# A change to a kernel

A Trainium2 kernel in raw Bass for eight cores. Each change is traced through the code before it is run; then its result is given, and at the end why.

## The inputs

From the reference program:

~~~python
D_MODEL = 1024
BATCH = 8
SEQ = 2048
DEPTH = 2
NORM_EPS = 1e-6
FFN_HALF = 0.5
D_FF = 2816
A_HEAD_DIM = 64
A_WIDTH = D_MODEL // 2
A_HEADS = A_WIDTH // A_HEAD_DIM
W_LORA = 64
A_LORA = 64
G_LORA = 128
GN_EPS = 64e-5
A_PROJ = 3 * A_WIDTH + W_LORA + A_LORA + G_LORA
A_SPLITS = (A_WIDTH, 2 * A_WIDTH, 3 * A_WIDTH, 3 * A_WIDTH + W_LORA,
            3 * A_WIDTH + W_LORA + A_LORA)
B_WIDTH = D_MODEL // 2
B_BLOCKS = 8
B_BLOCK_DIM = B_WIDTH // B_BLOCKS
CONV_WIDTH = 4
LRU_C = 8.0
IN_PROJ = A_PROJ + 2 * B_WIDTH
C_HEAD_DIM = 64
C_HEADS = D_MODEL // C_HEAD_DIM
C_WIDTH = C_HEADS * C_HEAD_DIM
Q_BLOCK = 128
def setup_inputs(seed: int = 0) -> dict:
    key = jax.random.key(seed)
    keys = iter(jax.random.split(key, 64))
    f32 = jnp.float32
    def nrm(shape, scale):
        return scale * jax.random.normal(next(keys), shape, f32)
    def gain(n):
        return 1.0 + nrm((n,), 0.05)
    def ffn_params(prefix, d):
        d[prefix + "_pre_g"] = gain(D_MODEL)
        d[prefix + "_post_g"] = gain(D_MODEL)
        d[prefix + "_w_in"] = nrm((D_MODEL, 2 * D_FF), D_MODEL ** -0.5)
        d[prefix + "_w_out"] = nrm((D_FF, D_MODEL), D_FF ** -0.5)
    d = {"x": nrm((BATCH, SEQ, D_MODEL), 1.0)}
    ffn_params("l0_ffn1", d)
    d["l0_mix_pre_g"] = gain(D_MODEL)
    d["l0_mix_post_g"] = gain(D_MODEL)
    d["l0_w_in"] = nrm((D_MODEL, IN_PROJ), D_MODEL ** -0.5)
    d["l0_mu"] = jax.random.uniform(next(keys), (A_PROJ,), f32, 0.0, 1.0)
    d["l0_w0"] = jnp.linspace(-6.0, -1.0, A_WIDTH, dtype=f32) + nrm((A_WIDTH,), 0.1)
    d["l0_w2"] = nrm((W_LORA, A_WIDTH), 0.1)
    d["l0_a0"] = nrm((A_WIDTH,), 0.1)
    d["l0_a2"] = nrm((A_LORA, A_WIDTH), A_LORA ** -0.5)
    d["l0_g2"] = nrm((G_LORA, A_WIDTH), G_LORA ** -0.5)
    d["l0_k_k"] = 0.85 + nrm((A_WIDTH,), 0.02)
    d["l0_k_a"] = 1.0 + nrm((A_WIDTH,), 0.02)
    d["l0_r_k"] = nrm((A_HEADS, A_HEAD_DIM), 0.1)
    d["l0_lnx_g"] = gain(A_WIDTH)
    d["l0_lnx_b"] = nrm((A_WIDTH,), 0.02)
    d["l0_conv_w"] = nrm((CONV_WIDTH, B_WIDTH), CONV_WIDTH ** -0.5)
    d["l0_conv_b"] = nrm((B_WIDTH,), 0.02)
    d["l0_gate_a_w"] = nrm((B_BLOCKS, B_BLOCK_DIM, B_BLOCK_DIM), B_BLOCK_DIM ** -0.5)
    d["l0_gate_a_b"] = nrm((B_WIDTH,), 0.02)
    d["l0_gate_x_w"] = nrm((B_BLOCKS, B_BLOCK_DIM, B_BLOCK_DIM), B_BLOCK_DIM ** -0.5)
    d["l0_gate_x_b"] = nrm((B_WIDTH,), 0.02)
    a_pow = jax.random.uniform(next(keys), (B_WIDTH,), f32, 0.9, 0.999) ** (1.0 / LRU_C)
    d["l0_lambda"] = jnp.log(a_pow) - jnp.log1p(-a_pow)
    d["l0_w_out"] = nrm((A_WIDTH + B_WIDTH, D_MODEL), (A_WIDTH + B_WIDTH) ** -0.5)
    ffn_params("l0_ffn2", d)
    ffn_params("l1_ffn1", d)
    d["l1_mix_pre_g"] = gain(D_MODEL)
    d["l1_mix_post_g"] = gain(D_MODEL)
    d["l1_w_qkv"] = nrm((D_MODEL, 3 * C_WIDTH), D_MODEL ** -0.5)
    d["l1_w_out"] = nrm((C_WIDTH, D_MODEL), C_WIDTH ** -0.5)
    ffn_params("l1_ffn2", d)
    return d
~~~

## The kernel

This version passes the check below. Parts that the changes do not touch are left out, as marked.

~~~python
import math
from contextlib import ExitStack
import numpy as np
import concourse.bass as bass
import concourse.mybir as mybir
from concourse.bass_utils import run_bass_kernel_spmd
F32 = mybir.dt.float32
BF16 = mybir.dt.bfloat16
AF = mybir.ActivationFunctionType
ALU = mybir.AluOpType
AX = mybir.AxisListType
SEQ = 2048
DM = 1024
DFF = 2816
NJ = 22
NORM_EPS = 1e-6
GN_EPS = 64e-5
NEG_EXP_HALF = -0.6065306597126334
N_CORES = 8
HS = (slice(0, 64), slice(64, 128))
class Sig:
    def __init__(self, name, sem, known):
        self.name, self.sem, self.known = name, sem, known
        self.n, self.at = 0, {}
    def inc(self, key, by=1):
        self.n += by
        self.at[key] = self.n
        return self.sem, by
    def __call__(self, key):
        return self.sem, (1 if self.known is None else self.known[key])
class Sigs:
    def __init__(self, nc, es, known):
        self.nc, self.es, self.known, self.all = nc, es, known, {}
    def __call__(self, name):
        if name not in self.all:
            sem = self.es.enter_context(self.nc.semaphore("s_" + name))
            self.all[name] = Sig(name, sem, None if self.known is None else self.known[name])
        return self.all[name]
class Eng:
    def __init__(self, e):
        self.e, self.past = e, {}
    def wait_ge(self, sem, value):
        if self.past.get(sem.name, 0) < value:
            self.past[sem.name] = value
            self.e.wait_ge(sem, value)
class Background:
    def __init__(self, out):
        self.out, self.q = out, []
    def add(self, chain, period=2):
        self.q.append([chain, period, period])
    def step(self, item):
        for st in item[0]:
            if st is None:
                return
            self.out.append(st)
        self.q.remove(item)
    def tick(self):
        for item in list(self.q):
            item[2] -= 1
            if item[2] <= 0:
                item[2] = item[1]
                self.step(item)
    def drain(self):
        while self.q:
            for item in list(self.q):
                self.step(item)
def ffn_order(k, ffns):
    out = []
    bg = Background(out)
    jobs = [2 * f + b for f in ffns for b in range(2)]
    def pre(ji):
        for sb in range(2):
            n = k.norm("ht", (ji, sb))
            yield ("sq", n, "x", (ji, sb))
            yield None
            yield ("stat", n)
            yield None
            yield ("std", n)
            yield None
            yield ("ht", n, ji, sb, 0)
            yield None
            yield ("ht", n, ji, sb, 1)
    def post(ji):
        for sb in range(2):
            n = k.norm("post", (("f", ji, sb), 7))
            yield ("sq", n, "y", (ji, sb))
            yield None
            yield ("stat", n)
            yield None
            yield ("std", n)
            yield None
            for d2 in range(4):
                if d2 > 0:
                    yield None
                yield ("post", n, ji, sb, d2)
# ... lines 96 to 115 left out
def up_index(ji, g, jj, sb):
    return ((ji * 2 + g) * 11 + jj) * 2 + sb
def down_index(ji, g, dc, sb):
    return ((ji * 2 + g) * 8 + dc) * 2 + sb
def act_square(k, n, src):
    if n >= 2:
        k.act.wait_ge(*k.s("stat")(n - 2))
    k.nc.scalar.activation(out=k.SQ[n % 2][:, :, :], in_=src, func=AF.Square).then_inc(*k.s("sq").inc(n))
def pe_stat(k, n):
    k.pe.wait_ge(*k.s("sq")(n))
    if n >= 2:
        k.pe.wait_ge(*k.s("std")(n - 2))
    for kc in range(8):
        mm = k.nc.tensor.matmul(k.PS[6 + n % 2][:, :], lhsT=k.ones_m[:, :], rhs=k.SQ[n % 2][:, kc, :],
                                start=(kc == 0), stop=(kc == 7))
    mm.then_inc(*k.s("stat").inc(n))
def act_std(k, n):
    k.act.wait_ge(*k.s("stat")(n))
    if n >= 2:
        k.act.wait_ge(*k.s(k.RSTD_USE[n - 2][0])(k.RSTD_USE[n - 2][1]))
    k.nc.scalar.activation(out=k.RSTD[n % 2][:, :], in_=k.PS[6 + n % 2][:, :], func=AF.Ln,
                           bias=k.eps[:, 0:1]).then_inc(*k.s("std").inc(n))
    k.act.wait_ge(*k.s("std")(n))
    k.nc.scalar.activation(out=k.RSTD[n % 2][:, :], in_=k.RSTD[n % 2][:, :], func=AF.Exp,
                           scale=-0.5).then_inc(*k.s("rstd").inc(n))
def pool_ffn(k, order):
    for st in order:
# ... lines 143 to 159 left out
    pe, mm = k.pe, k.nc.tensor.matmul
    for st in order:
# ... lines 162 to 198 left out
    for st in order:
# ... lines 200 to 228 left out
def dve_ffn(k, order):
    dve, nc = k.dve, k.nc
    for st in order:
# ... lines 232 to 263 left out
        elif st[0] == "post":
# ... lines 265 to 269 left out
            dve_post(k, n, k.YT, slice(sb * 512, (sb + 1) * 512), tok, k.GPOST[ji // 2], d2, ("f", ji, sb),
                     k.s("xadd"), (ji, sb, d2))
def dve_post(k, n, yt, cols, tok, gi, d2, key, done, done_key):
    for dc in (2 * d2, 2 * d2 + 1):
        v = k.nc.vector.scalar_tensor_tensor(
            out=yt[:, dc, cols], in0=yt[:, dc, cols], scalar=k.gains[:, gi, dc:dc + 1],
            in1=k.RSTD[n % 2][:, :], op0=ALU.mult, op1=ALU.mult)
        v.then_inc(*k.s("post").inc((key, dc)))
    for dc in (2 * d2, 2 * d2 + 1):
        k.dve.wait_ge(*k.s("post")((key, dc)))
        v = k.nc.vector.tensor_tensor(out=k.XT[:, dc, tok:tok + 512], in0=k.XT[:, dc, tok:tok + 512],
                                      in1=yt[:, dc, cols], op=ALU.add)
    v.then_inc(*done.inc(done_key))
LRU_STEPS = ((("xb0", 0), -0.10), (("xb0", 1), -0.10), (("xb0", 2), -0.10), (("xb0", 3), -0.10),
# ... lines 284 to 303 left out
    for st, tb, c in out:
        if st in ("px", "pg", "lo"):
# ... lines 306 to 312 left out
def sp_spill(k):
    for tb in range(4):
        cols = slice(tb * 512, (tb + 1) * 512)
        for d2 in range(4):
            k.sp.wait_ge(*k.s("xadd")((tb // 2, tb % 2, d2)))
            for kc in (2 * d2, 2 * d2 + 1):
                k.nc.sync.dma_start(out=k.spill[:, kc, cols], in_=k.XT[:, kc, cols]
                                    ).then_inc(*k.s(f"spill{tb}").inc("all", 16))
def sp_lru(k):
    nc = k.nc
    nc.sync.dma_start(out=k.PL, in_=k.D["l0_pl"][:, :].rearrange("p (c n) -> p c n", c=4)).then_inc(*k.s("pl").inc(0, 16))
    nc.sync.dma_start(out=k.PH[:, :, :], in_=k.D["l0_ph"][:, :].rearrange("p (h n) -> p h n", h=4)
                      ).then_inc(*k.s("ph").inc(0, 16))
    nc.sync.dma_start(out=k.MUL[:, :], in_=k.D["l0_mul"][:, :]).then_inc(*k.s("mul").inc(0, 16))
    nc.sync.dma_start(out=k.LNG[:, :, :], in_=k.D["l0_lnx"][:, :].rearrange("p (n c) -> p n c", n=2)
                      ).then_inc(*k.s("lnx").inc(0, 16))
    nc.sync.wait_ge(*k.s("lnx")(0))
# ... lines 330 to 350 left out
    for hp in range(3):
        nc.gpsimd.dma_start(out=k.WH[hp], in_=k.D["l0_w_hp"][hp].rearrange("p (kc n) -> p kc n", kc=8)
                            ).then_inc(*k.s(f"wh{hp}").inc(0, 16))
    for st, tb, c in order:
# ... lines 355 to 372 left out
    pe, mm = k.pe, k.nc.tensor.matmul
    def to_bank(key):
        b, emptied = k.LFILL[key]
        if emptied is not None:
            pe.wait_ge(*k.s(emptied[0])(emptied[1]))
        return k.PS[b]
    for st, tb, c in order:
        tok = slice(tb * 512, (tb + 1) * 512)
        if st == "stat":
            pe_stat(k, c)
        elif st in ("px", "pg"):
# ... lines 384 to 406 left out
def act_lru(k, order):
    act, f, oa, ov = k.act, k.nc.scalar.activation, k.s("oa"), k.s("ov")
    for st, tb, c in order:
        lp, la, lv, lg = (k.s(f"{x}{c % 4}") for x in ("lp", "la", "lv", "lg"))
        t = k.L[c % 4]
        bank = lambda name: k.PS[k.LFILL[(name, tb, c)][0]][:, :]
# ... lines 413 to 457 left out
        elif st == "fin":
            tok = slice(tb * 512, (tb + 1) * 512)
            act.wait_ge(*ov((tb, c, "st")))
            if c == 0:
                f(out=k.TWAL[64:128, tok], in_=k.MXL[0][64:128, :], func=AF.Copy)
                f(out=k.TWAL[0:64, tok], in_=k.MXL[0][0:64, :], func=AF.Tanh).then_inc(*oa.inc((tb, c, "fin")))
            else:
                f(out=k.SGL[:, tok], in_=k.MXL[1], func=AF.Sigmoid).then_inc(*oa.inc((tb, c, "fin")))
        elif st == "a":
            act.wait_ge(*la((tb, "R")))
# ... lines 468 to 472 left out
def dve_lru(k, order):
    dve, v, oa, ov = k.dve, k.nc.vector, k.s("oa"), k.s("ov")
    for st, tb, c in order:
# ... lines 476 to 511 left out
        elif st == "lo":
# ... lines 513 to 518 left out
            v.scalar_tensor_tensor(out=k.MXL[c][:, 0:1], in0=bank[:, 0:1], scalar=om, in1=last, op0=ALU.mult,
                                   op1=ALU.add).then_inc(*ov.inc((tb, c, "c0")))
            v.scalar_tensor_tensor(out=k.MXL[c][:, 1:512], in0=bank[:, 1:512], scalar=om, in1=tm[:, 0:511], op0=ALU.mult,
                                   op1=ALU.add).then_inc(*ov.inc((tb, c, "st")))
            dve.wait_ge(*ov((tb, c, "c0")))
            v.tensor_copy(out=last, in_=tm[:, 511:512]).then_inc(*ov.inc((tb, c, "cl")))
        elif st == "sq":
# ... lines 526 to 544 left out
def dve_const(k):
# ... lines 546 to 554 left out
    v.memset(k.BLK[0:64, 0:64], 1.0)
    v.memset(k.BLK[64:128, 64:128], 1.0).then_inc(*ov.inc("blk"))
    dve.wait_ge(*ov("blk"))
    v.tensor_scalar(out=k.BLKM[:, :], in0=k.BLK[:, :], scalar1=1.0 / 64, scalar2=None, op0=ALU.mult)
    for hp in range(4):
# ... lines 560 to 562 left out
    for hp in range(4):
# ... lines 564 to 572 left out
    bg = Background(out)
    def chain(tb):
        n = k.norm("post", (("o", m, tb), 7))
        yield ("sq", n, tb)
        yield None
        yield ("stat", n)
        yield None
        yield ("std", n)
        yield None
        for d2 in range(4):
            if d2 > 0:
                yield None
            yield ("post", n, tb, d2)
# ... lines 586 to 593 left out
def pe_outproj(k, m, order):
    pe, mm = k.pe, k.nc.tensor.matmul
    for st in order:
        if st[0] == "stat":
            pe_stat(k, st[1])
        elif st[0] == "proj":
# ... lines 600 to 604 left out
            for kc in range(8):
                v = mm(k.PS[4 + i % 2][:, :], lhsT=k.WO[:, kc, dc * 128:(dc + 1) * 128],
                       rhs=k.OT[:, kc, tb * 512:(tb + 1) * 512], start=(kc == 0), stop=(kc == 7))
            v.then_inc(*k.s("oproj").inc(i))
def act_outproj(k, m, order):
    act = k.act
    for st in order:
# ... lines 612 to 617 left out
        elif st[0] == "proj":
            _, tb, dc = st
            i = (m * 4 + tb) * 8 + dc
            act.wait_ge(*k.s("oproj")(i))
            if tb >= 2:
                act.wait_ge(*k.s("oadd")((m, tb - 2, dc // 2)))
            k.nc.scalar.activation(out=k.YTO[tb % 2][:, dc, :], in_=k.PS[4 + i % 2][:, :],
                                   func=AF.Copy).then_inc(*k.s("oy").inc(i))
def dve_outproj(k, m, order):
    for st in order:
        if st[0] == "post":
            _, n, tb, d2 = st
            k.dve.wait_ge(*k.s("rstd")(n))
            if m == 0:
                k.dve.wait_ge(*k.s(f"xback{tb}")("all"))
            dve_post(k, n, k.YTO[tb % 2], slice(0, 512), tb * 512, k.GMIX[m] + 1, d2, ("o", m, tb),
                     k.s("oadd"), (m, tb, d2))
AUNITS = [(g, hp, kt) for g in range(4) for hp in range(8) for kt in range(4 * g + 3, -1, -1)]
AFIRST = {(g, hp): AUNITS.index((g, hp, 4 * g + 3)) for g in range(4) for hp in range(8)}
ALAST = {(g, hp): AUNITS.index((g, hp, 0)) for g in range(4) for hp in range(8)}
def mixer1_order(k):
    out = []
    bg = Background(out)
    def norm(what, g, use):
        k.AN_USE.append(use)
        n = len(k.AN_USE) - 1
        return n, [("asq", n, what, g), None, ("astat", n), None, ("arstd", n, g), None]
    def pre(g):
        n, steps = norm("x", g, ("aht", g))
        yield from steps
        for half in range(2):
            yield ("aht", n, g, half)
            yield None
        for blk in range(4):
            for tp in range(2):
                yield ("pv", g, blk, tp)
                if tp == 1:
                    yield ("ldw", wq_index(g, blk, 0) + 3)
                yield None
            for hp in (2 * blk, 2 * blk + 1):
                yield ("pk", g, hp)
                yield None
                yield ("pq", g, hp)
                yield ("ldw", wq_index(g, blk, 1 + hp % 2) + 3)
                yield None
    def post(g):
        for dc in range(8):
            yield ("oproj", g, dc)
            yield ("ldwo", g * 8 + dc + 3)
            yield None
        n, steps = norm("y", g, ("apost", (g, 7)))
        yield from steps
        for d2 in range(4):
            yield ("apost", n, g, d2)
            yield None
    out.extend([("ldw", 0), ("ldw", 1), ("ldw", 2), ("ldwo", 0), ("ldwo", 1), ("ldwo", 2)])
    def after_first(rest):
        yield from rest
        yield from pre(1)
    first = pre(0)
    while not (out[-1][0] == "ldw" and out[-2] == ("pq", 0, 1)):
        st = next(first)
        if st is not None:
            out.append(st)
    out.extend([("kv", 0, 0), ("kv", 0, 1), ("qk", 0)])
    for i in range(len(AUNITS) + 2):
        if i + 1 < len(AUNITS):
            g, hp, kt = AUNITS[i + 1]
            if hp == 0 and kt == 4 * g + 3:
                bg.drain()
            out.append(("qk", i + 1))
        if i < len(AUNITS):
            g, hp, kt = AUNITS[i]
            if hp == 0 and kt == 4 * g + 3:
                if g < 3:
                    bg.add(pre(g + 1) if g > 0 else after_first(first), 1 if g < 2 else 2)
            out.append(("e", i))
        if i >= 2:
            out.append(("av", i - 2))
            g, hp, kt = AUNITS[i - 2]
            if kt == 0:
                out.append(("otev", g, hp))
                if hp == 7 and g < 3:
                    bg.add(post(g), 1 if g == 0 else 2)
                g2, hp2 = (g, hp + 2) if hp < 6 else (g + 1, hp - 6)
                if g2 < 4:
                    if hp2 < 2 and ("pq", g2, 7) not in out:
                        bg.drain()
# ... lines 706 to 719 left out
    for st in out:
        if st[0] in ("pv", "pk", "pq", "oproj", "astat"):
            k.SHARED_BANK[st] = emptied
            emptied = ("arms", st[1]) if st[0] == "astat" else ("aoprojev" if st[0] == "oproj" else st[0] + "ev", st[1:])
    return out
def wq_index(g, blk, r):
    return g * 12 + 3 * blk + r
def aunit(i):
    g, hp, kt = AUNITS[i]
    d = kt - 4 * g
    return g, hp, kt, d, max(d, 0) * 128
def sp_mixer1(k, order):
    sp, nc = k.sp, k.nc
    for st in order:
        if st[0] == "pk":
            _, g, hp = st
            i = g * 8 + hp
            sp.wait_ge(*k.s("pkev")((g, hp)))
            nc.sync.dma_start(out=k.kdram[hp, :, g * 512:(g + 1) * 512], in_=k.KST[i % 4][:, :]
                              ).then_inc(*k.s(f"kst{i % 4}").inc(i, 16))
        elif st[0] == "pv":
            _, g, blk, tp = st
            i = (g * 4 + blk) * 2 + tp
            sp.wait_ge(*k.s("pvev")((g, blk, tp)))
            for tt in range(2):
                nc.sync.dma_start(out=k.vdram[2 * blk:2 * blk + 2, :, 4 * g + 2 * tp + tt, :].rearrange("h p c -> p h c"),
                                  in_=k.VST[i % 4][:, tt, :].rearrange("p (h c) -> p h c", h=2)
                                  ).then_inc(*k.s(f"vst{i % 4}").inc(i, 16))
        elif st[0] == "kv":
            _, g, hp = st
            slot, j = hp % 2, g * 8 + hp
            if j >= 2:
                sp.wait_ge(*k.s("av")(ALAST[((j - 2) // 8, (j - 2) % 8)]))
            sp.wait_ge(*k.s(f"kst{j % 4}")(j))
            for tp in range(2):
                i = (g * 4 + hp // 2) * 2 + tp
                sp.wait_ge(*k.s(f"vst{i % 4}")(i))
            nc.sync.dma_start(out=k.KB[slot][:, 0:(g + 1) * 512], in_=k.kdram[hp, :, 0:(g + 1) * 512]
                              ).then_inc(*k.s(f"kld{slot}").inc(j, 16))
            nc.sync.dma_start(out=k.VB[slot][:, 0:4 * g + 4, :], in_=k.vdram[hp, :, 0:4 * g + 4, :]
                              ).then_inc(*k.s(f"vld{slot}").inc(j, 16))
def pool_mixer1(k, order):
    pool, nc = k.pool, k.nc
    pool.wait_ge(*k.s("zb")(0))
    nc.gpsimd.affine_select(out=k.NEGM[:, :], in_=k.ZB[:, :], pattern=[[1, 128]], compare_op=ALU.is_gt, fill=-30000.0,
                            base=0, channel_multiplier=-1).then_inc(*k.s("negm").inc(0))
    for st in order:
        if st[0] == "ldw" and st[1] < 48:
            n = st[1]
            (g, b), r = divmod((n - 3) // 3, 4), n % 3
            if n >= 3:
                pool.wait_ge(*(k.s("pv")((g, b, 1)) if r == 0 else k.s("pq")((g, 2 * b + r - 1))))
            b = n // 3 % 4
            src = k.wv_d[b] if r == 0 else k.wqk_d[2 * b + r - 1]
            nc.gpsimd.dma_start(out=k.WQ[n % 3][:, :, :], in_=src.rearrange("p (kc c) -> p kc c", kc=8)
                                ).then_inc(*k.s(f"wq{n % 3}").inc(n, 16))
        elif st[0] == "ldwo" and st[1] < 32:
            n = st[1]
            if n >= 3:
                pool.wait_ge(*k.s("aoproj")(((n - 3) // 8, (n - 3) % 8)))
            nc.gpsimd.dma_start(out=k.WOS[n % 3][:, :, :], in_=k.wo1_d[n % 8].rearrange("p (kc c) -> p kc c", kc=8)
                                ).then_inc(*k.s(f"wos{n % 3}").inc(n, 16))
        elif st[0] == "asq" and st[1] not in (0, 7):
            _, n, what, g = st
            pool.wait_ge(*k.s("astat")(n - 1))
            if what == "y":
                pool.wait_ge(*k.s("aoprojev")((g, 7)))
            src = k.XT[:, :, g * 512:(g + 1) * 512] if what == "x" else k.YT1[:, :, :]
            for kc in range(8):
                v = nc.gpsimd.tensor_tensor(out=k.ASQ[:, kc, :], in0=src[:, kc, :], in1=src[:, kc, :], op=ALU.mult)
            v.then_inc(*k.s("asqp").inc(n))
def pe_mixer1(k, order):
    pe, mm = k.pe, k.nc.tensor.matmul
    bank = k.P8[:, 7, :]
    for st in order:
        kind = st[0]
        if kind in ("pv", "pk", "pq", "oproj", "astat"):
            if k.SHARED_BANK[st] is not None:
                pe.wait_ge(*k.s(k.SHARED_BANK[st][0])(k.SHARED_BANK[st][1]))
        if kind == "astat":
            n = st[1]
            pe.wait_ge(*k.s("asqa" if n in (0, 7) else "asqp")(n))
            for kc in range(8):
                m = mm(bank, lhsT=k.ones_m[:, :], rhs=k.ASQ[:, kc, :], start=(kc == 0), stop=(kc == 7))
            m.then_inc(*k.s("astat").inc(n))
        elif kind == "pv":
            _, g, blk, tp = st
            n = wq_index(g, blk, 0)
            pe.wait_ge(*k.s(f"wq{n % 3}")(n))
            pe.wait_ge(*k.s("aht")(g))
            for tt in range(2):
                tok = (2 * tp + tt) * 128
                for kc in range(8):
                    m = mm(bank[:, tt * 256:(tt + 1) * 256], lhsT=k.HTQ[:, kc, tok:tok + 128], rhs=k.WQ[n % 3][:, kc, :],
                           start=(kc == 0), stop=(kc == 7))
            m.then_inc(*k.s("pv").inc(st[1:]))
        elif kind in ("pk", "pq"):
            _, g, hp = st
            n = wq_index(g, hp // 2, 1 + hp % 2)
            c0 = 0 if kind == "pq" else 128
            pe.wait_ge(*k.s(f"wq{n % 3}")(n))
            for kc in range(8):
                m = mm(bank, lhsT=k.WQ[n % 3][:, kc, c0:c0 + 128], rhs=k.HTQ[:, kc, :], start=(kc == 0), stop=(kc == 7))
            m.then_inc(*k.s(kind).inc(st[1:]))
        elif kind == "oproj":
            _, g, dc = st
            n = g * 8 + dc
            pe.wait_ge(*k.s(f"wos{n % 3}")(n))
            pe.wait_ge(*k.s("otev")((g, 7)))
            for kc in range(8):
                m = mm(bank, lhsT=k.WOS[n % 3][:, kc, :], rhs=k.OTQ[g % 2][:, kc, :], start=(kc == 0), stop=(kc == 7))
            m.then_inc(*k.s("aoproj").inc(st[1:]))
        elif kind == "qk":
            i = st[1]
            g, hp, kt, d, c0 = aunit(i)
            z = 2 * (i % 3)
            pe.wait_ge(*k.s(f"kld{hp % 2}")(g * 8 + hp))
# ... lines 837 to 864 left out
        elif kind == "av":
# ... lines 866 to 869 left out
            if d == 3:
                if j > 0:
                    pe.wait_ge(*k.s("otev")(((j - 1) // 8, (j - 1) % 8)))
                mm(k.P8[:, 6, :], lhsT=k.zeros[:, 0:128], rhs=k.ones_bf[:, :], start=True, stop=True)
            pe.wait_ge(*k.s("att")(i))
            for h in range(2):
                m = mm(k.P8[HS[h], 6, c0:512], lhsT=k.VB[hp % 2][:, kt, HS[h]], rhs=k.ATT[i % 3][:, h, c0:512],
                       start=False, stop=True, skip_group_check=True)
            m.then_inc(*k.s("av").inc(i))
def act_mixer1(k, order):
    act, f = k.act, k.nc.scalar.activation
    for st in order:
        kind = st[0]
        if kind == "asq" and st[1] in (0, 7):
            _, n, what, g = st
            if n > 0:
                act.wait_ge(*k.s("astat")(n - 1))
            if what == "y":
                act.wait_ge(*k.s("aoprojev")((g, 7)))
            f(out=k.ASQ[:, :, :], in_=k.XT[:, :, g * 512:(g + 1) * 512] if what == "x" else k.YT1[:, :, :],
              func=AF.Square).then_inc(*k.s("asqa").inc(n))
        elif kind == "arstd":
            n = st[1]
            act.wait_ge(*k.s("astat")(n))
            if n >= 2:
                act.wait_ge(*k.s(k.AN_USE[n - 2][0])(k.AN_USE[n - 2][1]))
            f(out=k.ARSTD[n % 2][:, :], in_=k.P8[:, 7, :], func=AF.Ln, bias=k.eps[:, 0:1]).then_inc(*k.s("arms").inc(n))
            act.wait_ge(*k.s("arms")(n))
            f(out=k.ARSTD[n % 2][:, :], in_=k.ARSTD[n % 2][:, :], func=AF.Exp, scale=-0.5).then_inc(*k.s("arstd").inc(n))
# ... lines 899 to 924 left out
def sums_later(i):
    g, hp, kt, d, c0 = aunit(i)
    return d != 3 and kt != 0
def dve_mixer1(k, order):
# ... lines 929 to 932 left out
    bank = k.P8[:, 7, :]
    for st in order:
        kind = st[0]
        if kind == "aht":
            _, n, g, half = st
            dve.wait_ge(*k.s("arstd")(n))
            if g > 0:
                dve.wait_ge(*k.s("pq")((g - 1, 7)))
            for kc in range(4 * half, 4 * half + 4):
                m = v.scalar_tensor_tensor(out=k.HTQ[:, kc, :], in0=k.XT[:, kc, g * 512:(g + 1) * 512],
                                           scalar=k.gains[:, k.GMIX[1], kc:kc + 1], in1=k.ARSTD[n % 2][:, :],
                                           op0=ALU.mult, op1=ALU.mult)
            if half == 1:
                m.then_inc(*k.s("aht").inc(g))
        elif kind == "pv":
            _, g, blk, tp = st
            i = (g * 4 + blk) * 2 + tp
            dve.wait_ge(*k.s("pv")(st[1:]))
            if i >= 4:
                dve.wait_ge(*k.s(f"vst{i % 4}")(i - 4))
            v.tensor_copy(out=k.VST[i % 4][:, :, :], in_=bank.rearrange("p (a b) -> p a b", a=2)
                          ).then_inc(*k.s("pvev").inc(st[1:]))
        elif kind == "pk":
            _, g, hp = st
            i = g * 8 + hp
            dve.wait_ge(*k.s("pk")(st[1:]))
            if i >= 4:
                dve.wait_ge(*k.s(f"kst{i % 4}")(i - 4))
            v.tensor_copy(out=k.KST[i % 4][:, :], in_=bank).then_inc(*k.s("pkev").inc(st[1:]))
        elif kind == "pq":
            _, g, hp = st
            dve.wait_ge(*k.s("pq")(st[1:]))
            if g >= 2:
                dve.wait_ge(*k.s("qk")(ALAST[(g - 2, hp)]))
            v.tensor_scalar(out=k.QT[g % 2][:, hp, :], in0=bank, scalar1=0.125, scalar2=None,
                            op0=ALU.mult).then_inc(*k.s("pqev").inc(st[1:]))
        elif kind == "otev":
            _, g, hp = st
            dve.wait_ge(*k.s("av")(ALAST[(g, hp)]))
            if g >= 2:
                dve.wait_ge(*k.s("aoproj")((g - 2, 7)))
            v.tensor_copy(out=k.OTQ[g % 2][:, hp, :], in_=k.P8[:, 6, :]).then_inc(*k.s("otev").inc((g, hp)))
        elif kind == "oproj":
            _, g, dc = st
            dve.wait_ge(*k.s("aoproj")(st[1:]))
            if g > 0:
                dve.wait_ge(*k.s("aadd")((g - 1, dc // 2)))
            v.tensor_copy(out=k.YT1[:, dc, :], in_=bank).then_inc(*k.s("aoprojev").inc(st[1:]))
# ... lines 981 to 992 left out
        elif kind == "acc" and sums_later(st[1]):
# ... lines 994 to 1004 left out
            if d >= 0:
                v.tensor_copy(out=k.ACC[:, :, c0:c1], in_=sp[:, :, c0:c1]).then_inc(*k.s("acc").inc((i, "new")))
            dve.wait_ge(*k.s("acc")((i, "new") if d >= 0 else i))
            dve.wait_ge(*k.s("tri")(i - 1))
            v.tensor_copy(out=k.ACCB[i % 2][:, :, c0:512], in_=k.ACC[:, :, c0:512]).then_inc(*k.s("accb").inc(i))
def home_attn(k, t):
    k.KB = [t("KB", [128, SEQ], BF16) for _ in range(2)]
    k.VB = [t("VB", [128, 16, 128], BF16) for _ in range(2)]
    k.KST = [t("KST", [128, 512], BF16) for _ in range(4)]
    k.VST = [t("VST", [128, 2, 256], BF16) for _ in range(4)]
    k.QT = [t("QT", [128, 8, 512], BF16) for _ in range(2)]
    k.HTQ = t("HTQ", [128, 8, 512], BF16)
    k.OTQ = [t("OTQ", [128, 8, 512], BF16) for _ in range(2)]
    k.WQ = [t("WQ", [128, 8, 256], BF16) for _ in range(3)]
    k.WOS = [t("WOS", [128, 8, 128], BF16) for _ in range(3)]
    k.E = [t("E", [128, 2, 512]) for _ in range(2)]
    k.SP = [t("SP", [128, 2, 512], BF16) for _ in range(4)]
    k.ATT = [t("ATT", [128, 2, 512], BF16) for _ in range(3)]
    k.ACC = t("ACC", [128, 2, 512])
# ... lines 1024 to 1031 left out
PROJ = ("r", "k", "v")
FRONT = ("sa", "pr", "pk", "pv", "kk", "cum", "nrm", "kh", "kn", "til")
MIDDLE = ("tV", "tB", "mN", "mQ", "tK", "s1", "tA", "x1", "s2", "mL", "x2", "s3", "mB", "x3", "s4", "mK", "x4", "s5",
          "r0", "x5")
BACK = ("u0", "m1", "gt", "rm", "c0", "c1", "c2", "c3", "c4", "c5", "c6", "c7", "y", "mean", "bn", "var", "t1", "out")
MASKED = {"mN": ("N", "Bt", "At", "MUS"), "mQ": ("Q", "At", "Bt", "MLS"), "mL": ("LAK", "Kt", "At", "MUS"),
          "mB": ("ARB", "Bt", "Rt", "MUI"), "mK": ("ARK", "Kt", "Rt", "MUI")}
MOVED = {"tV": ("V64", "VT"), "tB": ("B64", "Bt"), "tK": ("K64", "Kt"), "tA": ("A64", "At")}
NU = 16
LAGS = ((0.0, FRONT), (1.2, MIDDLE), (2.35, BACK))
RINGS = {"f": (0, 2), "m": (2, 3), "b": (5, 2)}
H_BANK = 7
CH = [slice(c * 64, (c + 1) * 64) for c in range(8)]
# ... lines 1045 to 1047 left out
        for lag, steps in LAGS:
# ... lines 1049 to 1052 left out
    for st, u in out:
# ... lines 1054 to 1063 left out
    if st in ("pr", "pk", "pv"):
# ... lines 1065 to 1067 left out
    if st in MOVED:
        return [("m", MOVED[st][0], ("ra", (u, MOVED[st][0])))]
    if st in MASKED:
# ... lines 1071 to 1083 left out
def sp_rwkv(k):
    k.sp.wait_ge(*k.s("rv")((NU - 1, "Bt")))
    k.sp.wait_ge(*k.s("rg")((NU - 1, "RK")))
    sp_reload(k, (0, 1, 4, 5))
def sp_reload(k, rows):
    for tb in range(4):
        cols = slice(tb * 512, (tb + 1) * 512)
        for kc in rows:
            k.nc.sync.dma_start(out=k.XT[:, kc, cols], in_=k.spill[:, kc, cols]
                                ).then_inc(*k.s(f"xback{tb}").inc("all", 16))
def pool_rwkv(k, order):
    pool, nc, rg = k.pool, k.nc, k.s("rg")
    tt, ts = nc.gpsimd.tensor_tensor, nc.gpsimd.tensor_scalar
    ra, rv, rp = k.s("ra"), k.s("rv"), k.s("rp")
    F = k.F
    for st, u in order:
        hp, q = u % 4, u // 4
        X = k.X[u % 3]
# ... lines 1102 to 1113 left out
        elif st == "kh":
# ... lines 1115 to 1119 left out
            pool.wait_ge(*rg((u, "KH1")))
            tt(out=F["KH"], in0=F["KH"], in1=F["k"], op=ALU.mult).then_inc(*rg.inc((u, "KH")))
            pool.wait_ge(*ra((u, "EC")))
            if u >= 4:
                pool.wait_ge(*rv((u - 3, "S0")))
            nc.gpsimd.tensor_copy(out=k.ECE[u % 7][:, :], in_=k.ECX[:, :, 64]).then_inc(*rg.inc((u, "ECE")))
        elif st == "kn":
            pool.wait_ge(*rv((u, "KKN")))
            if u > 0:
                pool.wait_ge(*rv((u - 1, "Bt")))
            tt(out=F["BA"], in0=F["KKN"], in1=k.A4[hp], op=ALU.mult).then_inc(*rg.inc((u, "BA")))
        elif st == "til":
            pool.wait_ge(*ra((u, "EN")))
            pool.wait_ge(*rg((u, "KH")))
            if u >= 3:
                pool.wait_ge(*rp((u - 3, "BN")))
                pool.wait_ge(*rv((u - 3, "RT2")))
            tt(out=X["Kt"], in0=F["KH"], in1=F["EN"], op=ALU.mult).then_inc(*rg.inc((u, "Kt")))
            pool.wait_ge(*rv((u, "r")))
            r3, x3 = F["r"].rearrange("p (a b) -> p a b", a=8), X["Rt"].rearrange("p (a b) -> p a b", a=8)
            tt(out=x3, in0=r3, in1=k.ECX[:, :, 1:65], op=ALU.mult).then_inc(*rg.inc((u, "Rt")))
            tt(out=X["RK"], in0=F["r"], in1=F["KH"], op=ALU.mult).then_inc(*rg.inc((u, "RK")))
        elif st == "mN":
            pool.wait_ge(*rv((u, "N")))
            if u >= 2:
                pool.wait_ge(*rp((u - 2, "M1")))
            tt(out=k.M[u % 2]["XA"], in0=k.N["N"], in1=k.ID8[:, :], op=ALU.add).then_inc(*rg.inc((u, "XA")))
        elif st == "t1":
            pool.wait_ge(*ra((u, "rs")))
            if u > 0:
                pool.wait_ge(*rv((u - 1, "t2")))
            tt(out=k.Z["t1"], in0=k.Z["d"], in1=k.Z["RS"], op=ALU.mult).then_inc(*rg.inc((u, "t1")))
def pe_rwkv(k, order):
    pe, mm = k.pe, k.nc.tensor.matmul
    ra, rv, rg, rp = k.s("ra"), k.s("rv"), k.s("rg"), k.s("rp")
    def to_bank(u, name):
        b, emptied = k.FILL[(u, name)]
        if emptied is not None:
            pe.wait_ge(*k.s(emptied[0])(emptied[1]))
        return k.PS[b]
    def products(out, lhs, rhs):
        for c in range(8):
            for hs in HS:
                m = mm(out[hs, CH[c]], lhsT=lhs[hs, CH[c]], rhs=rhs[hs, CH[c]], start=True, stop=True)
        return m
    def gather(out, lhs, rhs, first):
        for c in range(8):
            for hs in HS:
                m = mm(out[hs, CH[c]], lhsT=lhs[hs, CH[c]], rhs=rhs[hs, CH[c]], start=first and c == 0, stop=True,
                       skip_group_check=True)
        return m
    for st, u in order:
        hp, q = u % 4, u // 4
        tok = slice(q * 512, (q + 1) * 512)
        X, M = k.X[u % 3], k.M[u % 2]
        N = k.N
# ... lines 1176 to 1186 left out
        elif st in ("pr", "pk", "pv"):
# ... lines 1188 to 1198 left out
        elif st in MOVED:
# ... lines 1200 to 1206 left out
        elif st in MASKED:
# ... lines 1208 to 1213 left out
        elif st[0] == "s":
            l = int(st[1])
            P, Q = (N["N"], N["Q"]) if l % 2 == 1 else (N["N2"], N["Q2"])
# ... lines 1217 to 1294 left out
def act_rwkv(k, order):
    act, f = k.act, k.nc.scalar.activation
    ra, rv, rg, rp = k.s("ra"), k.s("rv"), k.s("rg"), k.s("rp")
    F, N, Z = k.F, k.N, k.Z
    for st, u in order:
        hp, q = u % 4, u // 4
        X, M = k.X[u % 3], k.M[u % 2]
        bank = lambda name: k.PS[k.FILL[(u, name)][0]][:, :]
# ... lines 1303 to 1311 left out
        elif st in ("pr", "pk", "pv"):
# ... lines 1313 to 1338 left out
        elif st in MOVED:
# ... lines 1340 to 1362 left out
        elif st in ("u0", "m1", "gt"):
# ... lines 1364 to 1385 left out
def dve_rwkv(k, order):
    dve, v = k.dve, k.nc.vector
    ra, rv, rg, rp = k.s("ra"), k.s("rv"), k.s("rg"), k.s("rp")
    F, N, Z = k.F, k.N, k.Z
    b3 = lambda ap: ap.rearrange("p (a b) -> p a b", a=8)
    for st, u in order:
        hp, q = u % 4, u // 4
        X, M = k.X[u % 3], k.M[u % 2]
        bank = lambda name: k.PS[k.FILL[(u, name)][0]][:, :]
        if st in ("pr", "pk", "pv"):
# ... lines 1396 to 1405 left out
            v.scalar_tensor_tensor(out=dst[:, 0:1], in0=bank(n)[:, 0:1], scalar=om, in1=last, op0=ALU.mult,
                                   op1=ALU.add).then_inc(*rv.inc((u, "c0" + n)))
            v.scalar_tensor_tensor(out=dst[:, 1:512], in0=bank(n)[:, 1:512], scalar=om, in1=tm[:, 0:511], op0=ALU.mult,
                                   op1=ALU.add).then_inc(*rv.inc((u, n)))
# ... lines 1410 to 1430 left out
        elif st in MASKED:
# ... lines 1432 to 1488 left out
GAIN_NAMES = ["l0_ffn1_pre_g", "l0_ffn1_post_g", "l0_mix_pre_g", "l0_mix_post_g", "l0_ffn2_pre_g", "l0_ffn2_post_g",
              "l1_ffn1_pre_g", "l1_ffn1_post_g", "l1_mix_pre_g", "l1_mix_post_g", "l1_ffn2_pre_g", "l1_ffn2_post_g"]
HALF_GAINS = [1, 5, 7, 11]
FFN_NAMES = ("l0_ffn1", "l0_ffn2", "l1_ffn1", "l1_ffn2")
class Kernel:
    GPRE = [0, 4, 6, 10]
    GPOST = [1, 5, 7, 11]
    GMIX = [2, 8]
    def __init__(self, es, known):
        self.nc = nc = bass.Bass("TRN2", target_bir_lowering=False)
        self.es, self.s = es, Sigs(nc, es, known)
        self.pe, self.act, self.dve = Eng(nc.tensor), Eng(nc.scalar), Eng(nc.vector)
        self.pool, self.sp = Eng(nc.gpsimd), Eng(nc.sync)
        self.n_barrier = {}
        self.RSTD_USE, self.AN_USE, self.SHARED_BANK = [], [], {}
        self.n_tiles = 0
    def norm(self, signal, key):
        self.RSTD_USE.append((signal, key))
        return len(self.RSTD_USE) - 1
    def barrier(self, eng):
        n = self.n_barrier.get(eng.e, 0)
        self.n_barrier[eng.e] = n + 1
        eng.e.drain().then_inc(self.bar, 1)
        eng.e.wait_ge(self.bar, 5 * (n + 1))
def dram(k):
    nc = k.nc
    def given(name, shape):
        return nc.dram_tensor(name, list(shape), F32, kind="ExternalInput").ap()
# ... lines 1517 to 1525 left out
    k.spill = nc.dram_tensor("xt_spill", [128, 8, SEQ], F32, kind="Internal").ap()
# ... lines 1527 to 1530 left out
    k.kdram = nc.dram_tensor("k_all", [8, 128, SEQ], BF16, kind="Internal").ap()
    k.vdram = nc.dram_tensor("v_all", [8, 128, 16, 128], BF16, kind="Internal").ap()
    k.outT = nc.dram_tensor("outT", [DM, SEQ], F32, kind="ExternalOutput").ap()
def home(k):
    nc = k.nc
    def place(es):
        def tile(name, shape, dt=F32):
            k.n_tiles += 1
            return es.enter_context(nc.sbuf_tensor(f"{name}_{k.n_tiles}", shape, dt))
        return tile
    t = place(k.es)
    k.bar = k.es.enter_context(nc.semaphore("bar"))
    k.XT = t("XT", [128, 8, SEQ])
# ... lines 1544 to 1554 left out
    k.P8 = k.es.enter_context(nc.psum_tensor("ps", [128, 8, 512], F32))
# ... lines 1556 to 1572 left out
    def __init__(self, flat):
        self.flat, self.n = flat, 0
    def f32(self, n):
        self.n += n
        return self.flat[:, self.n - n:self.n]
    def b16(self, n):
        return self.f32(n // 2).bitcast(BF16)
    def norm(self):
        return [self.b16(4096).rearrange("p (a b) -> p a b", a=8) for _ in range(2)], [self.f32(512) for _ in range(2)]
# ... lines 1582 to 1641 left out
def norm_at(k, which):
    k.SQ, k.RSTD = k.norm_home[which]
def sp_program(k, o):
    sp, nc = k.sp, k.nc
# ... lines 1646 to 1649 left out
        for kc in range(8):
# ... lines 1651 to 1783 left out
def build_program():
    _, known = build(None)
    nc, again = build(known)
    assert again == known
    return nc
def _col(v):
    return np.ascontiguousarray(np.asarray(v, np.float32).reshape(8, 128).T)
# ... lines 1791 to 1834 left out
_CACHE = {}
# ... lines 1836 to 1850 left out
~~~

## The check

Each version is built for the chip and then run in the instruction-level simulator with its race detector on. The run must end, and the outputs must be finite and agree with the reference within bounds. A version can fail by a data race, a semaphore race, a deadlock, NaN or inf, wrong values, a read of memory that it has not written, or a refusal by the build. The simulator fills memory that was never written with NaN and refuses most reads of bytes that still belong to an earlier tile. The race detector takes semaphore waits and drains, with what follows from them, as order. Queue order serves between TensorE's matmuls and transposes, except in the row-tile case below; on another engine it does not order a compute instruction's write after an earlier compute instruction's read, whatever the distance. It also counts as data races, when nothing orders them, two engines on one PSUM bank and 32-partition quadrant, reads included; two matmuls from different row tiles of one tiling mode into one bank and quadrant; and two Pool instructions in which different Q7 cores both read or both write the same 16 partitions, the cores being counted from each operand's start partition. A wait on an engine's compute instruction covers its earlier compute instructions. Most reads of SBUF or PSUM bytes last written under another tensor's name are refused, padding included.

## Change 1, to the kernel above

~~~diff
--- before.py
+++ after.py
@@ -642,24 +642,28 @@
         k.AN_USE.append(use)
         n = len(k.AN_USE) - 1
         return n, [("asq", n, what, g), None, ("astat", n), None, ("arstd", n, g), None]
-    def pre(g):
-        n, steps = norm("x", g, ("aht", g))
-        yield from steps
-        for half in range(2):
-            yield ("aht", n, g, half)
-            yield None
+    def pre(gs):
+        for g in gs:
+            n, steps = norm("x", g, ("aht", g))
+            yield from steps
+            for half in range(2):
+                yield ("aht", n, g, half)
+                yield None
         for blk in range(4):
-            for tp in range(2):
-                yield ("pv", g, blk, tp)
-                if tp == 1:
-                    yield ("ldw", wq_index(g, blk, 0) + 3)
-                yield None
+            for g in gs:
+                for tp in range(2):
+                    yield ("pv", g, blk, tp)
+                    if g == gs[-1] and tp == 1:
+                        yield ("ldw", wq_index(g, blk, 0) + 3)
+                    yield None
             for hp in (2 * blk, 2 * blk + 1):
-                yield ("pk", g, hp)
-                yield None
-                yield ("pq", g, hp)
-                yield ("ldw", wq_index(g, blk, 1 + hp % 2) + 3)
-                yield None
+                for g in gs:
+                    yield ("pk", g, hp)
+                    yield None
+                    yield ("pq", g, hp)
+                    if g == gs[-1]:
+                        yield ("ldw", wq_index(g, blk, 1 + hp % 2) + 3)
+                    yield None
     def post(g):
         for dc in range(8):
             yield ("oproj", g, dc)
@@ -671,11 +675,8 @@
             yield ("apost", n, g, d2)
             yield None
     out.extend([("ldw", 0), ("ldw", 1), ("ldw", 2), ("ldwo", 0), ("ldwo", 1), ("ldwo", 2)])
-    def after_first(rest):
-        yield from rest
-        yield from pre(1)
-    first = pre(0)
-    while not (out[-1][0] == "ldw" and out[-2] == ("pq", 0, 1)):
+    first = pre((0, 1))
+    while not (out[-1][0] == "ldw" and out[-2] == ("pq", 1, 1)):
         st = next(first)
         if st is not None:
             out.append(st)
@@ -690,12 +691,14 @@
             g, hp, kt = AUNITS[i]
             if hp == 0 and kt == 4 * g + 3:
                 if g < 3:
-                    bg.add(pre(g + 1) if g > 0 else after_first(first), 1 if g < 2 else 2)
+                    bg.add(pre((g + 1,)) if g > 0 else first, 1 if g < 2 else 2)
             out.append(("e", i))
         if i >= 2:
             out.append(("av", i - 2))
             g, hp, kt = AUNITS[i - 2]
             if kt == 0:
+                while g > 0 and ("oproj", g - 1, 7) not in out:
+                    bg.tick()
                 out.append(("otev", g, hp))
                 if hp == 7 and g < 3:
                     bg.add(post(g), 1 if g == 0 else 2)
@@ -723,7 +726,11 @@
             emptied = ("arms", st[1]) if st[0] == "astat" else ("aoprojev" if st[0] == "oproj" else st[0] + "ev", st[1:])
     return out
 def wq_index(g, blk, r):
-    return g * 12 + 3 * blk + r
+    return max(g - 1, 0) * 12 + 3 * blk + r
+def kpos(g, hp):
+    return hp * 2 + g if g < 2 else g * 8 + hp
+def vpos(g, blk, tp):
+    return (blk * 2 + g) * 2 + tp if g < 2 else (g * 4 + blk) * 2 + tp
 def aunit(i):
     g, hp, kt = AUNITS[i]
     d = kt - 4 * g
@@ -733,13 +740,13 @@
     for st in order:
         if st[0] == "pk":
             _, g, hp = st
-            i = g * 8 + hp
+            i = kpos(g, hp)
             sp.wait_ge(*k.s("pkev")((g, hp)))
             nc.sync.dma_start(out=k.kdram[hp, :, g * 512:(g + 1) * 512], in_=k.KST[i % 4][:, :]
                               ).then_inc(*k.s(f"kst{i % 4}").inc(i, 16))
         elif st[0] == "pv":
             _, g, blk, tp = st
-            i = (g * 4 + blk) * 2 + tp
+            i = vpos(g, blk, tp)
             sp.wait_ge(*k.s("pvev")((g, blk, tp)))
             for tt in range(2):
                 nc.sync.dma_start(out=k.vdram[2 * blk:2 * blk + 2, :, 4 * g + 2 * tp + tt, :].rearrange("h p c -> p h c"),
@@ -750,9 +757,9 @@
             slot, j = hp % 2, g * 8 + hp
             if j >= 2:
                 sp.wait_ge(*k.s("av")(ALAST[((j - 2) // 8, (j - 2) % 8)]))
-            sp.wait_ge(*k.s(f"kst{j % 4}")(j))
+            sp.wait_ge(*k.s(f"kst{kpos(g, hp) % 4}")(kpos(g, hp)))
             for tp in range(2):
-                i = (g * 4 + hp // 2) * 2 + tp
+                i = vpos(g, hp // 2, tp)
                 sp.wait_ge(*k.s(f"vst{i % 4}")(i))
             nc.sync.dma_start(out=k.KB[slot][:, 0:(g + 1) * 512], in_=k.kdram[hp, :, 0:(g + 1) * 512]
                               ).then_inc(*k.s(f"kld{slot}").inc(j, 16))
@@ -764,9 +771,10 @@
     nc.gpsimd.affine_select(out=k.NEGM[:, :], in_=k.ZB[:, :], pattern=[[1, 128]], compare_op=ALU.is_gt, fill=-30000.0,
                             base=0, channel_multiplier=-1).then_inc(*k.s("negm").inc(0))
     for st in order:
-        if st[0] == "ldw" and st[1] < 48:
+        if st[0] == "ldw" and st[1] < 36:
             n = st[1]
             (g, b), r = divmod((n - 3) // 3, 4), n % 3
+            g += 1
             if n >= 3:
                 pool.wait_ge(*(k.s("pv")((g, b, 1)) if r == 0 else k.s("pq")((g, 2 * b + r - 1))))
             b = n // 3 % 4
@@ -779,7 +787,7 @@
                 pool.wait_ge(*k.s("aoproj")(((n - 3) // 8, (n - 3) % 8)))
             nc.gpsimd.dma_start(out=k.WOS[n % 3][:, :, :], in_=k.wo1_d[n % 8].rearrange("p (kc c) -> p kc c", kc=8)
                                 ).then_inc(*k.s(f"wos{n % 3}").inc(n, 16))
-        elif st[0] == "asq" and st[1] not in (0, 7):
+        elif st[0] == "asq" and st[1] not in (0, 1, 7):
             _, n, what, g = st
             pool.wait_ge(*k.s("astat")(n - 1))
             if what == "y":
@@ -798,7 +806,7 @@
                 pe.wait_ge(*k.s(k.SHARED_BANK[st][0])(k.SHARED_BANK[st][1]))
         if kind == "astat":
             n = st[1]
-            pe.wait_ge(*k.s("asqa" if n in (0, 7) else "asqp")(n))
+            pe.wait_ge(*k.s("asqa" if n in (0, 1, 7) else "asqp")(n))
             for kc in range(8):
                 m = mm(bank, lhsT=k.ones_m[:, :], rhs=k.ASQ[:, kc, :], start=(kc == 0), stop=(kc == 7))
             m.then_inc(*k.s("astat").inc(n))
@@ -810,7 +818,7 @@
             for tt in range(2):
                 tok = (2 * tp + tt) * 128
                 for kc in range(8):
-                    m = mm(bank[:, tt * 256:(tt + 1) * 256], lhsT=k.HTQ[:, kc, tok:tok + 128], rhs=k.WQ[n % 3][:, kc, :],
+                    m = mm(bank[:, tt * 256:(tt + 1) * 256], lhsT=k.HTQ[g % 2][:, kc, tok:tok + 128], rhs=k.WQ[n % 3][:, kc, :],
                            start=(kc == 0), stop=(kc == 7))
             m.then_inc(*k.s("pv").inc(st[1:]))
         elif kind in ("pk", "pq"):
@@ -819,7 +827,7 @@
             c0 = 0 if kind == "pq" else 128
             pe.wait_ge(*k.s(f"wq{n % 3}")(n))
             for kc in range(8):
-                m = mm(bank, lhsT=k.WQ[n % 3][:, kc, c0:c0 + 128], rhs=k.HTQ[:, kc, :], start=(kc == 0), stop=(kc == 7))
+                m = mm(bank, lhsT=k.WQ[n % 3][:, kc, c0:c0 + 128], rhs=k.HTQ[g % 2][:, kc, :], start=(kc == 0), stop=(kc == 7))
             m.then_inc(*k.s(kind).inc(st[1:]))
         elif kind == "oproj":
             _, g, dc = st
@@ -827,7 +835,7 @@
             pe.wait_ge(*k.s(f"wos{n % 3}")(n))
             pe.wait_ge(*k.s("otev")((g, 7)))
             for kc in range(8):
-                m = mm(bank, lhsT=k.WOS[n % 3][:, kc, :], rhs=k.OTQ[g % 2][:, kc, :], start=(kc == 0), stop=(kc == 7))
+                m = mm(bank, lhsT=k.WOS[n % 3][:, kc, :], rhs=k.OTQ[:, kc, :], start=(kc == 0), stop=(kc == 7))
             m.then_inc(*k.s("aoproj").inc(st[1:]))
         elif kind == "qk":
             i = st[1]
@@ -880,7 +888,7 @@
     act, f = k.act, k.nc.scalar.activation
     for st in order:
         kind = st[0]
-        if kind == "asq" and st[1] in (0, 7):
+        if kind == "asq" and st[1] in (0, 1, 7):
             _, n, what, g = st
             if n > 0:
                 act.wait_ge(*k.s("astat")(n - 1))
@@ -936,17 +944,17 @@
         if kind == "aht":
             _, n, g, half = st
             dve.wait_ge(*k.s("arstd")(n))
-            if g > 0:
-                dve.wait_ge(*k.s("pq")((g - 1, 7)))
+            if g > 1:
+                dve.wait_ge(*k.s("pq")((g - 2, 7)))
             for kc in range(4 * half, 4 * half + 4):
-                m = v.scalar_tensor_tensor(out=k.HTQ[:, kc, :], in0=k.XT[:, kc, g * 512:(g + 1) * 512],
+                m = v.scalar_tensor_tensor(out=k.HTQ[g % 2][:, kc, :], in0=k.XT[:, kc, g * 512:(g + 1) * 512],
                                            scalar=k.gains[:, k.GMIX[1], kc:kc + 1], in1=k.ARSTD[n % 2][:, :],
                                            op0=ALU.mult, op1=ALU.mult)
             if half == 1:
                 m.then_inc(*k.s("aht").inc(g))
         elif kind == "pv":
             _, g, blk, tp = st
-            i = (g * 4 + blk) * 2 + tp
+            i = vpos(g, blk, tp)
             dve.wait_ge(*k.s("pv")(st[1:]))
             if i >= 4:
                 dve.wait_ge(*k.s(f"vst{i % 4}")(i - 4))
@@ -954,7 +962,7 @@
                           ).then_inc(*k.s("pvev").inc(st[1:]))
         elif kind == "pk":
             _, g, hp = st
-            i = g * 8 + hp
+            i = kpos(g, hp)
             dve.wait_ge(*k.s("pk")(st[1:]))
             if i >= 4:
                 dve.wait_ge(*k.s(f"kst{i % 4}")(i - 4))
@@ -969,9 +977,9 @@
         elif kind == "otev":
             _, g, hp = st
             dve.wait_ge(*k.s("av")(ALAST[(g, hp)]))
-            if g >= 2:
-                dve.wait_ge(*k.s("aoproj")((g - 2, 7)))
-            v.tensor_copy(out=k.OTQ[g % 2][:, hp, :], in_=k.P8[:, 6, :]).then_inc(*k.s("otev").inc((g, hp)))
+            if g >= 1:
+                dve.wait_ge(*k.s("aoproj")((g - 1, 7)))
+            v.tensor_copy(out=k.OTQ[:, hp, :], in_=k.P8[:, 6, :]).then_inc(*k.s("otev").inc((g, hp)))
         elif kind == "oproj":
             _, g, dc = st
             dve.wait_ge(*k.s("aoproj")(st[1:]))
@@ -1013,8 +1021,8 @@
     k.KST = [t("KST", [128, 512], BF16) for _ in range(4)]
     k.VST = [t("VST", [128, 2, 256], BF16) for _ in range(4)]
     k.QT = [t("QT", [128, 8, 512], BF16) for _ in range(2)]
-    k.HTQ = t("HTQ", [128, 8, 512], BF16)
-    k.OTQ = [t("OTQ", [128, 8, 512], BF16) for _ in range(2)]
+    k.HTQ = [t("HTQ", [128, 8, 512], BF16) for _ in range(2)]
+    k.OTQ = t("OTQ", [128, 8, 512], BF16)
     k.WQ = [t("WQ", [128, 8, 256], BF16) for _ in range(3)]
     k.WOS = [t("WOS", [128, 8, 128], BF16) for _ in range(3)]
     k.E = [t("E", [128, 2, 512]) for _ in range(2)]
~~~

### Trace

1. Hunks in order.
- `pre(gs)`: norms and `aht` for every g, then per block `pv`, `pk`, `pq` for both groups; `ldw` only after the last group.
- `first = pre((0, 1))`; the loop stops after `("pq", 1, 1)`; `after_first` goes.
- `bg.add(pre((g + 1,)) ... else first, ...)`, and a new `while` tick before `otev`.
- `wq_index`, `kpos`, `vpos`: indices for WQ, KST and VST slots.
- `sp_mixer1`: kst and vst keys.
- `pool_mixer1`: limit 36, `g += 1`, Pool square skips n = 1.
- PE: asqa for n = 1, `HTQ[g % 2]`, single OTQ.
- ACT: squares n = 1.
- DVE: `aht` waits `pq((g - 2, 7))`, new indices, `otev` waits `aoproj((g - 1, 7))`.
- `home_attn`: HTQ two buffers, OTQ one.

2. Space and names. HTQ gains 8*512*2 = 8192 B per partition and OTQ loses 8192 B, so the total is unchanged. Every printed use of `k.HTQ` gets an index, and both printed uses of `k.OTQ` lose theirs. Other uses, if any, lie in left-out lines.

3. First trips of the order: norm 0, `aht` 0 halves, norm 1, `aht` 1 halves, pv(0,0,0), pv(0,0,1), pv(1,0,0), pv(1,0,1), ldw 3, pk/pq(0,0), pk/pq(1,0), ldw 4, pk/pq(0,1), pk/pq(1,1), ldw 5. Now `out[-1]` is an ldw and `out[-2]` is ("pq",1,1), so the loop ends.

4. Do weights get replaced too early? Groups 0 and 1 share `wq_index` 3*blk + r (0..11); g = 2 has 12..23, g = 3 has 24..35. Pool ldw 3: (0,0), r = 0, `g += 1`, so it waits pv((1,0,1)), the last reader of weight 0. ldw 14: 11//3 = 3, so (0,3), r = 2 waits pq((1,7)). ldw 15 waits pv((2,0,1)). ldw 35: 32//3 = 10, so (2,2), g = 3, r = 2 waits pq((3,5)). Sources `n // 3 % 4` agree. The last pre emits up to 38, cut at 36. Each slot's last reader is waited for.

5. Square buffer. n = 0 and 1 on ACT: n = 1 waits `astat` 0. Pool's n = 2 waits `astat` 1, which follows `asqa` 1. asqa counts 1, 2, 3 for n = 0, 1, 7. There are still eight norms, so 7 is post(3). ARSTD[0] and [1] are first filled by 0 and 1; n = 2 waits AN_USE[0] = ("aht", 0). Chained without a gap.

6. HTQ. aht 2 rewrites HTQ[0] after pq(0,7). Readers pv, pk and pq of group 0 are all earlier on TensorE, whose matmuls complete in program order as the Trainium skill's TensorE page states. aht 3 waits pq(1,7) for HTQ[1]. PE's pv waits `aht`(g), and pk and pq of that g follow it.

7. KST and VST. pk order gives kpos 0 (0,0), 1 (1,0), 2 (0,1), ... 15 (1,7), 16 (2,0), ... 31: consecutive. vpos: blk 0 gives 0,1 for g 0 and 2,3 for g 1, then 4. order aside, DVE waits i-4 before each overwrite, so increments on one kst or vst semaphore are serial from one fill to the next. kv(1,0) waits kst1 at 16 (kpos 1), vst2 and vst3 at 32; could a later increment meet it? Increment 5 on kst1 follows DVE's wait for 16, so no. The group 0 columns of kdram were awaited by SP at kv(0,0). Writes of pk(1,hp) use columns 512:1024, disjoint from kv(0,hp)'s read.

8. OTQ single. otev(1,0) overwrites slice 0 after `aoproj((0,7))`, the last reader. Order cycle? DVE would hang if oproj(0,7) stood after otev(1,0) and behind PE's next av with d == 3 in the list. The queue then holds post, so the loop ends. For g = 2 and 3, post(g-1) has period 2 and the same loop supplies the rest. Pool's `ldwo` waits only aoproj(n-3), which is earlier. PE's next av with d == 3 waits the preceding otev, emitted later than those oprojs. Acyclic.

9. QT: pq(1,hp) now comes earlier, into QT[1], which nothing read before. pq(2,hp) waits qk(ALAST(0,hp)). This holds.

10. Pace: does background emission keep up in group 0? After the stop the first step consumes only a None. With one chunk per tick: tick 2 pv(0,1,0), 3 pv(0,1,1), 4 pv(1,1,0), 5 pv(1,1,1), 6 pk(0,2), 7 pq(0,2). kv(0,2) follows otev(0,0), at i = 5 (ALAST(0,0) = 3). Before the change pk(0,2) came at tick 4. Block 2: pq(0,4) comes at tick 1 + 12 + 6 = 19, where it was 11; qk 16 is appended at i = 15. With exactly one tick per unit and nothing forcing emission, SP would wait at kv(0,2) for kst0's second increment, which it issues itself further on, and on PE the pq that qk 16 needs would be queued behind it.

11. The deciding lines are the 14 left out directly after `bg.drain()` in the kv branch; they hold the kv append and the loop's tick. Their number of ticks, and whether they force ("pk", g2, hp2) or ("pq", g2, hp2) before kv, do not show. The printed guard `hp2 < 2 and ("pq", g2, 7) not in out` covers only hp2 < 2. So the hang is conditional on unseen lines, not shown.

12. Later groups: kv(1,0) is emitted at otev(0,6), where the guard drains `first` if ("pq", 1, 7) is not yet out, so all of group 1 is out. pre(2) and pre(3) are likewise drained, if not yet out, before their groups. pk DMAs on SP behind a kv wait only for earlier av. No further cycle appears.

13. DVE operands: the same instruction forms on SBUF and banks 6 and 7, and SHARED_BANK is rebuilt from the final list, so each fill of bank 7 waits for the preceding evacuation.

14. Weighing. All printed buffers, slots and semaphore keys agree. The riskiest new access is otev's write to the single OTQ, closed by `dve.wait_ge(*k.s("aoproj")((g - 1, 7)))` with the tick loop. The remaining risk is a deadlock from group 0's doubled background work, which printed lines cannot confirm. A pass is the likelier forecast, with deadlock as the alternative.

Verdict before the run: it passes the check (chance of passing: 62 in 100).

### Result

The version passed the check.

## Why change 1 passed

A near version deadlocked:

~~~text
DeadlockException: Deadlock detected!
simulate(): machine quiescent with 5 timeline(s) still parked — deadlock:
  Core 0: DVE waits for PE, PE waits for DVE.
  Core 0: DVE is stuck at I-4349 (EventSemaphore, just before kernel.py:980): s_aoproj (Sem170) is 14 and must be >= 16. PE I-33614 (Matmult, kernel.py:836) would add 1, but comes 13 instructions after I-33601, where PE is stuck; 17 more instructions would add to it.
  Core 0: PE is stuck at I-33601 (EventSemaphore, just before kernel.py:879): s_otev (Sem168) is 16 and must be >= 17. DVE I-4350 (TensorCopy, kernel.py:980) would add 1, but comes 1 instruction after I-4349, where DVE is stuck; 15 more instructions would add to it.
[cut]
~~~

From that version to this one:

~~~diff
--- before.py
+++ after.py
@@ -698,4 +698,6 @@
             g, hp, kt = AUNITS[i - 2]
             if kt == 0:
+                while g > 0 and ("oproj", g - 1, 7) not in out:
+                    bg.tick()
                 out.append(("otev", g, hp))
                 if hp == 7 and g < 3:
~~~

The change could most easily have broken at the single `OTQ`. `otev` now rewrites it one group later under `dve.wait_ge(*k.s("aoproj")((g - 1, 7)))`, where the kernel before had two buffers and waited for `(g - 2, 7)`. DVE and PE both follow the order list. PE's `av` for the pair after that `otev` waits for it, so an `oproj` of group g-1 that stands behind this wait can never run. The order is safe when every `oproj` of group g-1 stands ahead of the first `otev` of group g. The line that ensures it is `while g > 0 and ("oproj", g - 1, 7) not in out:` with `bg.tick()`.

The near version lacks only those two lines. In its message DVE wants `s_aoproj` >= 16, which is `aoproj((1, 7))`, and has 14: 8 from group 0 and 6 from group 1. PE wants `s_otev` >= 17, which is `otev(2,0)`, the copy standing one instruction behind DVE's wait. PE's missing matmul comes 13 instructions after its own wait.

`bg.add(post(g), 1 if g == 0 else 2)` gives `post(1)` period 2, and pair (2,0) has 12 units. At one tick per unit (likely; the tick line is left out) 6 `oproj` fit, which matches 14. The rule comes from the code and the message: engines that wait on each other's later instructions never proceed. The pass in the simulator settles nothing about the chip.

The trace in hindsight. The forecast was right. Step 8 decided it: it named the order cycle, the added loop that removes it, and period 2 for the later groups. It did not count how many `oproj` would be missing; the near run shows two, (1,6) and (1,7), at `otev(2,0)`. 

Steps 10 and 11 left open a hang in group 0 from the doubled background work. They rested on left-out lines, including the guess that those hold the kv append and the tick. The pass settles that no such hang occurs, without showing which line prevents it. Step 12's place for kv(1,0) rests on the same lines. Step 2 left unprinted uses of `HTQ` and `OTQ` open; the pass shows that none broke the build.

To carry over. When a double buffer becomes single and its rewrite waits on the previous group's last reader, check in the emitted order that all those readers precede the rewrite, counting background steps against their period.
